# A change to a kernel

A Trainium2 kernel in raw Bass. Each change is traced through the code before it is run; then its result is given, and at the end why.

## The inputs

From the reference program:

~~~python
D_MODEL = 1024
BATCH = 1
SEQ = 128
DEPTH = 2
DEC_BATCH = 1
DEC_SEQ = 512
PAST_LEN = 128
GRID_W = 64
EPS = 1e-6
ADA_CHUNKS = 6
GLA_W = D_MODEL // 4
GLA_DK = 64
GLA_DV = 64
GLA_HEADS = GLA_W // GLA_DV
GLA_RANK = 16
GLA_NORMALIZER = 16.0
GLA_CHUNK = 64
CONV_W = D_MODEL // 4
CONV_GROUPS = 4
CONV_K = 31
HEAD_DIM = 64
ATT_W = D_MODEL // 2
ATT_HEADS = ATT_W // HEAD_DIM
ATT_KV_HEADS = 2
ATT_GROUP = ATT_HEADS // ATT_KV_HEADS
Q_BLOCK = 128
ROPE_THETA = 10000.0
MIX_W = GLA_W + CONV_W + ATT_W
IN_SIZES = (GLA_HEADS * GLA_DK, GLA_HEADS * GLA_DK, GLA_W, GLA_W, GLA_RANK, GLA_RANK,
            CONV_W, CONV_W, ATT_W, ATT_KV_HEADS * HEAD_DIM, ATT_KV_HEADS * HEAD_DIM)
IN_COLS = sum(IN_SIZES)
PEER_HEADS = 8
PEER_NKEYS = 128
PEER_EXPERTS = PEER_NKEYS * PEER_NKEYS
PEER_DKEY = 128
PEER_TOPK = 16
TOKEN_BLOCK = 128
kernel_name = 'hymba_gla_conformer_gqa_peer_diffusion_step'
~~~

The reference program's inputs, by name, type and shape:

~~~text
x_prompt: float32 [1, 128, 1024]
x_sample: float32 [1, 512, 1024]
c: float32 [1, 1024]
cache_k: float32 [1, 2, 128, 2, 64]
cache_v: float32 [1, 2, 128, 2, 64]
state_gla: float32 [1, 2, 2, 4, 64, 64]
c_ctx: float32 [1024]
ada_w: float32 [2, 1024, 6144]
ada_b: float32 [2, 6144]
norm1_g: float32 [2, 1024]
norm2_g: float32 [2, 1024]
w_in: float32 [2, 1024, 2336]
gla_a_w_f: float32 [2, 16, 256]
gla_a_b_f: float32 [2, 256]
gla_a_w_b: float32 [2, 16, 256]
gla_a_b_b: float32 [2, 256]
gla_norm_g: float32 [2, 4, 64]
conv_w: float32 [2, 31, 256]
conv_b: float32 [2, 256]
conv_norm_g: float32 [2, 256]
conv_norm_b: float32 [2, 256]
q_norm_g: float32 [2, 64]
k_norm_g: float32 [2, 64]
w_out: float32 [2, 1024, 1024]
peer_wq: float32 [2, 1024, 1024]
peer_keys: float32 [2, 8, 2, 128, 64]
peer_u: float32 [2, 16384, 1024]
peer_v: float32 [2, 16384, 1024]
~~~

## The kernel

This version passes the check below. Parts that the changes do not touch are left out, as marked.

~~~python
import numpy as np
import concourse.bass as bass
from concourse import mybir
from contextlib import ExitStack
F32 = mybir.dt.float32
U32 = mybir.dt.uint32
BF16 = mybir.dt.bfloat16
ALU = mybir.AluOpType
ACT = mybir.ActivationFunctionType
AX = mybir.AxisListType
P = 128
D = 1024
KT = D // P
DEPTH = 2
N_SAMPLE, N_PROMPT = 512, 128
NTOK = N_SAMPLE + N_PROMPT
NT = NTOK // P
NT_S = N_SAMPLE // P
# ... lines 19 to 25 left out
HEADS, TOPK, NKEYS = 8, 16, 128
# ... lines 27 to 31 left out
T = 40
C_ID, C_MEAN, C_ROT, C_DUP, C_MASK, C_COS, C_SIN, C_SCAN, C_IOTA, C_ONE, C_EYE2 = (
    0, 128, 256, 384, 640, 896, 1408, 1920, 2560, 2576, 2578)
C_END = 2642
HALF = P // 2
R_CB, R_CNG, R_CNB, R_GLG, R_ABF, R_ABB, R_QG, R_KG, R_END = 62, 64, 66, 68, 70, 72, 74, 75, 76
def group_of(t):
    return 0 if t < NT_S else 1
def build(nc, x_prompt, x_sample, c, cache_k, cache_v, state_gla, c_ctx, ada_w, ada_b, norm1_g, norm2_g,
# ... lines 41 to 44 left out
    with ctx:
        def sb(name, shape, dt=F32):
            return ctx.enter_context(nc.sbuf_tensor(name, shape, dt))
        def sem(name):
            return ctx.enter_context(nc.semaphore(name))
        CST = sb("constants", [P, C_END])
        X = sb("residual", [P, NT, D])
        MOD2 = sb("peer_modulation", [P, 3, 2, D])
        ident = CST[:, C_ID:C_ID + P]
        mean_mat = CST[:, C_MEAN:C_MEAN + P]
        rot_mat = CST[:, C_ROT:C_ROT + P]
        masks = CST[:, C_MASK:C_MASK + 256].rearrange("p (a b) -> p a b", a=2)
        cos_t = CST[:, C_COS:C_COS + N_SAMPLE]
        sin_t = CST[:, C_SIN:C_SIN + N_SAMPLE]
        scan_keep = CST[:, C_SCAN:C_SCAN + NTOK]
# ... lines 60 to 66 stand in the diff
        vec = sb("vec_columns", [P, R_END])
        eps_c = sb("eps_column", [P, 1])
        gla_w = sb("gla_gate_w", [32, 2, 256])
        e_last = sb("gla_chunk_decay", [P, 4, NCH])
# ... lines 71 to 90 left out
        w_h = sb("expert_weight", [P, 16])
        A = sb("arena", [P, 37680])
        def at(start, n):
# ... lines 94 to 105 stand in the diff
        win = [at3(16384 + 1024 * i, KT, P) for i in range(WRING)]
        SQ = at(19456, NTOK)
        SD = at(20096, NTOK)
        RT = at(20736, N_SAMPLE)
        CK = at(21248, P)
        KC = at(21376, P)
# ... lines 112 to 118 stand in the diff
        GQ = at3(29184, 2, NTOK)
        GG = at3(30464, 2, NTOK)
# ... lines 121 to 145 left out
        TMP = at(34168, D)
# ... lines 147 to 162 left out
        PS = ctx.enter_context(nc.psum_tensor("ps", [P, 8, 512], F32))
        PSF = PS[:, :, :].rearrange("p b n -> p (b n)")
        def pair(i):
            return PSF[:, 1024 * i:1024 * i + 1024]
# ... lines 167 to 176 stand in the diff
            "ot_ps", "ot_ready",
            "cx_mean", "cx_cent", "cx_sq", "cx_var", "cx_sd", "cx_ready",
            "z_ps", "z_ready", "conv_done", "ln_done", "b_ready", "ex_done", "el_ready", "qk_ready", "kk_ps",
            "kk_ready", "st_zero", "dS_ps", "st_ready", "a_ps", "atm_ready", "og_ps", "og_sq", "og_var", "og_sd",
            "mix_ps", "res_read", "res_done",
            "keys_zero", "keys_ps", "keys_ready", "ss2_done", "ms2_done", "sd2_done", "h2_ready", "h2t_ps", "h2t_ready",
            "q_ps", "q_ready", "sc_ps", "sc_now", "sc_taken", "idx_ready", "exp_done", "u_free",
# ... lines 184 to 190 stand in the diff
        v_in = [sem(f"v_in{i}") for i in range(RING)]
        step_sem = {e: sem(f"{e}_step") for e in ("dve", "act")}
        class Steps:
            def __init__(self, eng, which):
                self.eng, self.sem, self.n = eng, step_sem[which], 0
            def do(self, ins):
                self.n += 1
                ins.then_inc(self.sem, 1)
            def after(self, n):
                self.eng.wait_ge(self.sem, n)
            def link(self, ins):
                self.do(ins)
                self.after(self.n)
# ... lines 204 to 207 left out
        BLOCKS = ([(CG[:, 0, :], P, CG0), (CV[:, 0, :], P, CV0), (CG[:, 1, :], P, CG0 + P), (CV[:, 1, :], P, CV0 + P)]
                  + [(AK, P, AK0)] + [(AQ[:, j, :], P, AQ0 + P * j) for j in range(4)]
                  + [(GA, 32, GA0)]
                  + [(GK[:, j, :], P, GK0 + P * j) for j in range(2)]
# ... lines 212 to 221 stand in the diff
        STEPS = [(t, h) for t in range(NT) for h in range(8)]
        NS = len(STEPS)
# ... lines 224 to 243 left out
        N_OUT = 10
        GROUPS = range(2)
# ... lines 246 to 258 stand in the diff
                sp.dma_start(win[b % WRING][:, :, 0:w], wi[:, :, c0:c0 + w]).then_inc(win_in[b % WRING], 16)
            def load_vectors(l):
                for ct in range(2):
                    sp.dma_start(vec_rows[TAPS * ct:TAPS * ct + TAPS, :],
                                 conv_w[l, :, P * ct:P * ct + P]).then_inc(S["vec_in"], 16)
                for r, v in ((R_CB, conv_b[l]), (R_CNG, conv_norm_g[l]), (R_CNB, conv_norm_b[l]),
                             (R_GLG, gla_norm_g[l].rearrange("h e -> (h e)")), (R_ABF, gla_a_b_f[l]),
                             (R_ABB, gla_a_b_b[l])):
                    sp.dma_start(vec_rows[r:r + 2, :], v.rearrange("(a b) -> a b", a=2)).then_inc(S["vec_in"], 16)
                for r, v in ((R_QG, q_norm_g), (R_KG, k_norm_g)):
                    for half in range(2):
                        sp.dma_start(vec_rows[r:r + 1, 64 * half:64 * half + 64],
                                     v[l:l + 1, :]).then_inc(S["vec_in"], 16)
                sp.dma_start(CK, cache_k[0, l].rearrange("s h d -> s (h d)")).then_inc(S["ck_in"], 16)
            def load_rows(l, dst, first, rows, name):
                for g in GROUPS:
                    src = scratch[l, g, D * first:D * (first + rows)].rearrange("(r d) -> r d", r=rows)
                    sp.dma_start(dst[:, :, g, :], src.unsqueeze(0).to_broadcast([P, rows, D])).then_inc(S[name], 16)
# ... lines 277 to 302 stand in the diff
                sp.dma_start(w_v[:, :, 256:384], wi[:, :, AV0:AV0 + P]).then_inc(S["wv_in"], 16)
                for b in range(NB):
                    if b + WRING < NB:
                        sp.wait_ge(S["proj_ps"], NB * l + b + 1)
                        load_block(l, b + WRING)
                    if b == 0:
                        sp.wait_ge(S["ht_ps"], NT * l + NT)
                        sp.dma_start(CVAL, cache_v[0, l].rearrange("s h d -> s (h d)")).then_inc(S["misc_in"], 16)
# ... lines 311 to 328 stand in the diff
                for i in range(4):
                    for hb in range(2):
                        q = slice(64 * hb, 64 * hb + 64)
# ... lines 332 to 339 left out
            def out_project(l):
# ... lines 341 to 343 left out
                sp.dma_start(gain2, norm2_g[l:l + 1, :].to_broadcast([P, D])).then_inc(S["gain2_in"], 16)
# ... lines 345 to 349 left out
                sp.dma_start(WOUT[1], wo[:, 4:8, :]).then_inc(wout_in[1], 16)
                sp.dma_start(WQ, peer_wq[l].rearrange("(k p) n -> p k n", p=P)).then_inc(S["wq_in"], 16)
# ... lines 352 to 375 stand in the diff
                    stage(l)
            for t in range(NT):
                sp.wait_ge(S["y_ready"], NT * (DEPTH - 1) + t + 1)
                dst = y_sample[0, P * t:P * t + P, :] if t < NT_S else y_prompt[0]
                sp.dma_start(dst, X[:, t, :]).then_inc(S["out_done"], 16)
            sp.wait_ge(S["out_done"], 16 * (N_OUT * DEPTH + NT))
        @block.gpsimd
# ... lines 383 to 388 stand in the diff
                    pool.wait_ge(S["m_row_done"], WIDE)
                pool.memset(UP[:, :, :], 0.0)
                pool.wait_ge(S["vec_ready"], l + 1)
                pool.wait_ge(S["ht_ps"], NT * l + NT)
                pool.drain().then_inc(S["pad_ready"], 1)
                pool.wait_ge(S["proj_ev"], NB * l + 2)
# ... lines 395 to 415 left out
                pool.wait_ge(S["res_done"], NT * (l + 1))
                pool.wait_ge(S["ss2_done"], 2 * (l + 1))
                def gather_u(g, k):
# ... lines 419 to 421 left out
                    if n * TOPK + k >= RING:
                        pool.wait_ge(S["u_free"], n * TOPK + k + 1 - RING)
# ... lines 424 to 426 left out
                def gather_v(g, k):
                    n = T * l + g
                    if n * TOPK + k >= RING:
                        pool.wait_ge(S["v_free"], n * TOPK + k + 1 - RING)
# ... lines 431 to 442 left out
        def _(pe):
            def mm(out, lhsT, rhs, start=True, stop=True):
                return pe.matmul(out, lhsT, rhs, start=start, stop=stop)
            def wide(out, lhsT, rhs, start=True, stop=True):
# ... lines 447 to 482 stand in the diff
                    pe.wait_ge(S["sq_ready"], NU * l + u + 1)
                    if u:
                        pe.wait_ge(S["sd_ready"], NU * l + u)
                    wide(pair(0), mean_mat, SQ).then_inc(S["var_ps"], 1)
                def rotated(u):
# ... lines 488 to 490 left out
                    mm(PS[:, 2, :], rot_mat, UNITS[u][0][:, 0:N_SAMPLE]).then_inc(S["rot_ps"], 1)
                for b, (_, w, _c) in enumerate(BLOCKS):
                    pe.wait_ge(win_in[b % WRING], 16 * (len(range(b % WRING, NB, WRING)) * l + b // WRING + 1))
                    if b >= 2:
                        pe.wait_ge(S["proj_ev"], NB * l + b - 1)
                    for k in range(KT):
                        m = wide(pair(2 + b % 2)[0:w], win[b % WRING][:, k, 0:w], HT[:, k, :], k == 0, k == KT - 1)
                    m.then_inc(S["proj_ps"], 1)
# ... lines 499 to 502 left out
                    if 11 <= b < 15:
                        i = b - 11
                        if i == 0:
                            pe.wait_ge(S["misc_in"], 48 * (l + 1))
                            pe.wait_ge(S["sd_ready"], NU * (l + 1))
                            pe.wait_ge(S["proj_ev"], NB * l + 10)
                        else:
                            pe.wait_ge(S["z_ready"], 4 * l + i)
                        wide(pair(0), gla_w[:, i // 2, P * (i % 2):P * (i % 2) + P], GA).then_inc(S["z_ps"], 1)
# ... lines 512 to 517 stand in the diff
                    if i >= 2:
                        pe.wait_ge(S["p_ready"], NS * l + i - 1)
                    q = slice(64 * (h % 2), 64 * (h % 2) + 64)
# ... lines 521 to 534 left out
                def values(i):
# ... lines 536 to 540 left out
                    for s, vt in enumerate(v):
                        m = mm(PS[:, 6, 64 * h:64 * h + 64], PRT[:, i % 2, P * s:P * s + P],
                               vt[:, 64 * (h // 4):64 * (h // 4) + 64], s == 0, s == len(v) - 1)
                    m.then_inc(S["o_ps"], 1)
# ... lines 545 to 551 stand in the diff
                        m = pe.transpose(PS[:, 7, P * j:P * j + P], OTOK[:, P * j:P * j + P], ident)
                    m.then_inc(S["ot_ps"], 1)
                pe.wait_ge(S["rope_done"], NU * (l + 1))
                pe.wait_ge(S["z_ready"], 4 * (l + 1))
                pe.wait_ge(S["kout_ready"], l + 1)
                for kv in range(2):
                    dup = CST[:, C_DUP + P * kv:C_DUP + P * kv + P]
                    o = pair(kv)
                    mm(o[:, 0:512], dup, AK[:, 0:512])
                    mm(o[:, 512:640], dup, KC)
                    mm(o[:, 640:768], dup, AK[:, N_SAMPLE:NTOK]).then_inc(S["dup_ps"], 1)
# ... lines 563 to 569 left out
                pe.wait_ge(S["proj_ev"], NB * (l + 1))
# ... lines 571 to 574 left out
                for i in range(NS + 4):
# ... lines 576 to 579 left out
                    if i == 2:
# ... lines 581 to 590 stand in the diff
                        out_transposes((i - 11) // 8)
# ... lines 592 to 605 left out
            def gla(l):
                for ct in range(2):
                    wide(pair(ct), mean_mat, CX[:, ct, :]).then_inc(S["cx_mean"], 1)
# ... lines 609 to 640 left out
                for hp in range(2):
                    pe.wait_ge(S["og_sq"], 2 * l + hp + 1)
                    wide(pair(hp), mean_mat, OSQ[:, hp, :]).then_inc(S["og_var"], 1)
            def tile_transposes(l, t):
                n = NT * l + t
# ... lines 646 to 653 stand in the diff
                        m = pe.transpose(PS[:, 7, P * k:P * k + P], H2[:, t % 2, c:c + P], ident)
                    m.then_inc(S["h2t_ps"], 1)
                    pe.wait_ge(S["h2t_ready"], 2 * n + part + 1)
            def query(l, g):
                h = g % HEADS
                if T * l + g:
                    pe.wait_ge(S["q_ready"], T * l + g)
                    pe.wait_ge(S["sc_now"], T * l + g)
# ... lines 662 to 664 left out
            def key_scores(l, g):
                pe.wait_ge(S["q_ready"], T * l + g + 1)
                if T * l + g:
                    pe.wait_ge(S["sc_now"], T * l + g)
                mm(PS[:, 6, 128:384], QT, KEYS[:, g % HEADS, :]).then_inc(S["sc_ps"], 1)
            def out_project(l):
                def mix(t, half):
                    if t >= 2 and half == 0:
                        pe.wait_ge(S["res_read"], NT * l + t - 1)
                    if t == 0:
                        pe.wait_ge(wout_in[half], 16 * (l + 1))
# ... lines 676 to 688 left out
                pe.wait_ge(S["keys_ready"], l + 1)
# ... lines 690 to 701 left out
            def peer(l):
                pe.wait_ge(S["res_read"], NT * (l + 1))
                query(l, 2)
                key_scores(l, 2)
                for g in range(T):
                    t, h, n = g // HEADS, g % HEADS, T * l + g
                    if h == 0 and NT * l + t:
                        pe.wait_ge(S["acc_out"], NT * l + t)
# ... lines 710 to 719 stand in the diff
                            if k == 6:
# ... lines 721 to 723 left out
                        pe.wait_ge(S["diag_ready"], n * TOPK + k + 2)
# ... lines 725 to 751 left out
        @block.scalar
        def _(act):
# ... lines 754 to 780 stand in the diff
                    act.wait_ge(S["proj_ev"], NB * l + 4 + u + 1)
                    act.activation(SQ, UNITS[u][0], ACT.Square).then_inc(S["sq_ready"], 1)
                def deviation(u):
# ... lines 784 to 786 left out
                    act.activation(SD, pair(0)[:, 0:NTOK], ACT.Sqrt, bias=eps_c[:, 0:1]).then_inc(S["sd_ready"], 1)
                for b, (dst, w, _c) in enumerate(BLOCKS):
                    act.wait_ge(S["proj_ps"], NB * l + b + 1)
                    f = ACT.Sigmoid if b in (0, 2) else ACT.Silu if b >= NB - 2 else ACT.Copy
                    act.activation(dst, pair(2 + b % 2)[0:w, 0:NTOK], f).then_inc(S["proj_ev"], 1)
# ... lines 792 to 795 left out
                    if b >= 12:
# ... lines 797 to 799 left out
                        act.activation(LA[:, i, :], pair(0)[:, 0:NTOK], ACT.Identity, bias=vec[:, col:col + 1])\
                            .then_inc(S["z_ready"], 1)
# ... lines 802 to 807 stand in the diff
                    act.wait_ge(S["nmax_ready"], NS * l + i + 1)
# ... lines 809 to 813 left out
                    act.activation(PR[:, i % 2, 0:nk], pair(i % 2)[:, 0:nk], ACT.Exp, bias=nmax[:, i % 4:i % 4 + 1],
                                   scale=0.125, accum_out=psum_p[:, t % 2, h:h + 1]).then_inc(S["p_ready"], 1)
                def evacuate(i):
# ... lines 817 to 820 left out
                    act.activation(PRT[:, i % 2, 0:nk], pair(2)[:, 0:nk], ACT.Copy).then_inc(S["pt_act"], 1)
                def out_evacuate(t):
                    act.wait_ge(S["ot_ps"], NT * l + t + 1)
                    act.activation(MIX[:, 4:8, P * t:P * t + P], PS[:, 7, :].rearrange("p (j n) -> p j n", j=4),
                                   ACT.Copy).then_inc(S["ot_ready"], 1)
                for kv in range(2):
                    act.wait_ge(S["dup_ps"], 2 * l + kv + 1)
                    act.activation(KTD[:, kv, :], pair(kv)[:, 0:768], ACT.Copy).then_inc(S["dup_ready"], 1)
                def values_out(t):
                    act.wait_ge(S["vt_ps"], NT * l + t + 1)
                    act.activation(VT[:, t, :], PS[:, VBANK[t % 3], 0:384], ACT.Copy).then_inc(S["vt_ready"], 1)
# ... lines 832 to 834 left out
                for i in range(NS + 5):
# ... lines 836 to 841 left out
                    if i == NS + 2:
                        act.activation(LZ[:, :, :], LZ[:, :, :], ACT.Ln, bias=1.0).then_inc(S["ln_done"], 1)
# ... lines 844 to 847 left out
                    if 2 <= i < NS + 2 and i % 2 == 0:
# ... lines 849 to 856 stand in the diff
                    act.activation(CSQ[:, ct, :], CX[:, ct, :], ACT.Square).then_inc(S["cx_sq"], 1)
# ... lines 858 to 861 left out
                for i in range(4):
                    act.wait_ge(S["b_ready"], 4 * l + i + 1)
                    act.activation(QD[:, i, :], LA[:, i, :], ACT.Exp, scale=1 / 16)
# ... lines 865 to 871 stand in the diff
                        .then_inc(S["kk_ready"], 1)
# ... lines 873 to 875 left out
                for hp in range(2):
                    act.wait_ge(S["og_ps"], 2 * NT * l + NT * (hp + 1))
                    act.activation(OG[:, hp, :], pair(hp)[:, 0:NTOK], ACT.Copy)
                    act.activation(OSQ[:, hp, :], pair(hp)[:, 0:NTOK], ACT.Square).then_inc(S["og_sq"], 1)
# ... lines 880 to 883 left out
            def query_out(l, g):
# ... lines 885 to 888 left out
                act.activation(QT, PS[:, 6, 0:P], ACT.Copy).then_inc(S["q_ready"], 1)
# ... lines 890 to 903 left out
            def expert_gelu(l, g):
                act.wait_ge(S["u_free"], (T * l + g + 1) * TOPK)
                act.activation(gelu_h[:, :], act_h[:, :], ACT.Gelu).then_inc(S["gelu_done"], 1)
            def tile_out(l, t):
                for part in range(2):
                    act.wait_ge(S["h2t_ps"], 2 * (NT * l + t) + part + 1)
                    act.activation(H2T[:, 4 * part:4 * part + 4, :], PS[:, 7, :].rearrange("p (k n) -> p k n", k=4),
                                   ACT.Copy).then_inc(S["h2t_ready"], 1)
            def out_project(l):
# ... lines 913 to 915 left out
                def deviation(first, last, part):
                    act.sem_inc(S["ss2_done"], 1)
                    act.wait_ge(S["ms2_done"], 2 * l + part + 1)
                    act.activation(rms[:, first:last], rstd[:, first:last], ACT.Sqrt).then_inc(S["sd2_done"], 1)
# ... lines 920 to 926 left out
                act.activation(KEYS[64:128, :, 128:256], kv[64:128], ACT.Copy).then_inc(S["keys_ready"], 1)
# ... lines 928 to 938 left out
            def peer(l):
# ... lines 940 to 944 left out
                for g in range(T):
# ... lines 946 to 949 left out
                    for k in range(TOPK):
                        if g + 3 < T:
                            if k == 2:
                                query_out(l, g + 3)
                            if k == 7:
# ... lines 955 to 963 stand in the diff
                            .then_inc(S["diag_ready"], 1)
                    if g + 1 < T:
                        expert_gelu(l, g + 1)
                    if h == HEADS - 1:
                        act.wait_ge(S["v_free"], (n + 1) * TOPK)
                        if NT * l + t:
                            act.wait_ge(S["y_ready"], NT * l + t)
                        act.activation(TMP, pair(2), ACT.Copy).then_inc(S["turned_out"], 1)
                        act.wait_ge(S["acc_ps"], NT * l + t + 1)
                        act.activation(TMP, pair(0), ACT.Copy).then_inc(S["acc_out"], 1)
# ... lines 974 to 983 left out
        @block.vector
        def _(dve):
            st = Steps(dve, "dve")
# ... lines 987 to 997 stand in the diff
                st.after(st.n)
            def project(l):
                dve.wait_ge(S["ss_done"], l + 1)
# ... lines 1001 to 1015 stand in the diff
                        for o, n, q in SEGS:
                            st.after(st.n - 1)
# ... lines 1018 to 1023 left out
                dve.wait_ge(S["ht_ps"], NT * (l + 1))
                dve.wait_ge(S["proj_ev"], NB * l + 4)
# ... lines 1026 to 1028 left out
                for u, (src, g) in enumerate(UNITS):
                    dve.wait_ge(S["sd_ready"], NU * l + u + 1)
                    st.link(dve.reciprocal(SD, SD))
                    stt(src, src, vec[:, g:g + 1], SD, ALU.mult, ALU.mult).then_inc(S["n_ready"], 1)
# ... lines 1033 to 1036 left out
                    tt(s5, s5, RT, ALU.add).then_inc(S["rope_done"], 1)
# ... lines 1038 to 1143 left out
            def route(l, g):
# ... lines 1145 to 1173 left out
                if n >= LIVE:
                    dve.wait_ge(S["v_free"], (n - LIVE + 1) * TOPK)
# ... lines 1176 to 1178 left out
            def head_dots(l, g):
                n = T * l + g
                for k in range(TOPK):
# ... lines 1182 to 1184 left out
                    dve.tensor_tensor_reduce(out=UR[:, k % RING, :], in0=UR[:, k % RING, :], in1=pair(1),
                                             scale=1.0, scalar=0.0, op0=ALU.mult, op1=ALU.add,
                                             accum_out=act_h[:, k:k + 1]).then_inc(S["u_free"], 1)
# ... lines 1188 to 1193 left out
            def residual(l, t):
                dve.wait_ge(S["acc_out"], NT * l + t + 1)
                st.link(tt(TMP, TMP, MOD2[:, 2, group_of(t), :], ALU.mult))
                tt(X[:, t, :], X[:, t, :], TMP, ALU.add).then_inc(S["y_ready"], 1)
# ... lines 1198 to 1204 stand in the diff
                def reciprocal_rms(first, last, part):
                    dve.wait_ge(S["ss2_done"], 2 * l + part + 1)
                    ts(rstd[:, first:last], sumsq[:, 1, first:last], 1.0 / D, EPS, ALU.mult, ALU.add)\
# ... lines 1208 to 1210 left out
                dve.wait_ge(S["gain2_in"], 16 * (l + 1))
                dve.wait_ge(S["mod2_in"], 32 * (l + 1))
                scale_gain(MOD2, gain2)
                dve.wait_ge(S["gate_in"], 32 * (l + 1))
# ... lines 1215 to 1256 left out
    same = p[:, None] // CHUNK == p[None, :] // CHUNK
# ... lines 1258 to 1292 left out
~~~

## The check

Each version is built for the chip and then run in the instruction-level simulator with its race detector on. The run must end, and the outputs must be finite and agree with the reference within bounds. A version can fail by a data race, a semaphore race, a deadlock, NaN or inf, wrong values, a read of memory that it has not written, or a refusal by the build. The simulator fills memory that was never written with NaN and refuses most reads of bytes that still belong to an earlier tile. The race detector takes semaphore waits and drains, with what follows from them, as order. Queue order serves between TensorE's matmuls and transposes, except in the row-tile case below; on another engine it does not order a compute instruction's write after an earlier compute instruction's read, whatever the distance. It also counts as data races, when nothing orders them, two engines on one PSUM bank and 32-partition quadrant, reads included; two matmuls from different row tiles of one tiling mode into one bank and quadrant; and two Pool instructions in which different Q7 cores both read or both write the same 16 partitions, the cores being counted from each operand's start partition. A wait on an engine's compute instruction covers its earlier compute instructions. Most reads of SBUF or PSUM bytes last written under another tensor's name are refused, padding included.

## Change 1, to the kernel above

~~~diff
--- before.py
+++ after.py
@@ -60,7 +60,9 @@
         iota16 = CST[:, C_IOTA:C_IOTA + 16]
         eye2 = CST[:, C_EYE2:C_EYE2 + HALF]
         cond = sb("cond", [P, 2, KT])
-        cond_s = sb("cond_silu", [P, KT, 2])
+        cond_s = sb("cond_silu", [P, KT, 32])
+        mod_col = sb("modulation_columns", [P, DEPTH, 2 * KT, 2])
+        gain_col = sb("gain_columns", [P, DEPTH, KT])
         sumsq = sb("sumsq", [P, 2, 8])
         rms = sb("rms", [P, 8])
         rstd = sb("rstd", [P, 8])
@@ -94,12 +96,12 @@
             return A[:, start:start + n]
         def at3(start, a, b):
             return A[:, start:start + a * b].rearrange("p (a b) -> p a b", a=a)
-        MOD1 = A[:, 0:6144].rearrange("p (r g d) -> p r g d", r=3, g=2)
-        wide_slab = [at3(i, KT, 512) for i in (21504, 25600, 6144, 13312)]
-        m_row = A[0:2, 29696:31744]
-        ada_bias = A[0:2, 31744:33792]
-        ada_slab = [at3(35192 + 1152 * i, KT + 1, P) for i in range(2)]
-        m_chunk = A[0:2, 37496:37624]
+        GATE1 = at3(4096, 2, D)
+        wide_slab = [at3(i, KT, 512) for i in (0, 21504, 25600, 29696)]
+        m_first = at3(33800, 4, P)
+        ada_bias = A[0:1, 34320:36368]
+        ada_slab = [at3(i, KT + 1, 256) for i in (35192, 2560)]
+        m_chunk = at(37496, P)
         HT = at3(6144, KT, NTOK)
         hbuf = at3(11264, 2, D)
         w_v = at3(13312, KT, 384)
@@ -112,7 +114,6 @@
         CV = at3(21504, 2, NTOK)
         CG = at3(22784, 2, NTOK)
         AQ = at3(24064, 4, NTOK)
-        gain1 = at(33144, D)
         AK = at(26624, NTOK)
         GA = A[0:32, 27264:27904]
         GK = at3(27904, 2, NTOK)
@@ -167,10 +168,10 @@
         def zp(i):
             return pair((i + 2) % 4)
         S = {n: sem(n) for n in (
-            "const_in", "cond_in", "x_in", "adab_in", "gain1_in", "gain2_in", "mod_in", "gate_in", "mod2_in", "vec_in",
+            "const_in", "cond_in", "x_in", "adab_in", "gain1_in", "gain2_in", "gate_in", "mod2_in", "vec_in",
             "wv_in", "ck_in", "misc_in", "st_in", "keys_in", "wq_in",
-            "cond_ready", "m_ps", "m_row_done", "mod_out",
-            "ss_done", "ms_done", "sd_done", "h_ready", "ht_ps", "ht_ready", "vec_ps", "vec_ready", "proj_ps",
+            "cond_zero", "cond_ready", "m_ps", "m_row_done", "mod_out", "mc_ps", "mc_done", "mc_ready",
+            "ss_done", "ms_done", "sd_done", "h_ready", "ht_ps", "ht_act", "ht_dve", "vec_ps", "vec_ready", "proj_ps",
             "proj_ev", "vt_ps", "vt_ready", "kc_ps", "kc_ready", "sq_ready", "var_ps", "sd_ready", "n_ready",
             "rot_ps", "rope_done", "kout_ps", "kout_ready", "pad_ready",
             "dup_ps", "dup_ready", "s_ps", "nmax_ready", "p_ready", "pt_ps", "pt_act", "pt_dve", "o_ps", "o_ready",
@@ -184,7 +185,7 @@
             "v_free", "gelu_done", "w_ready", "diag_ready", "turned_out", "acc_ps", "acc_out", "y_ready", "zeros_ready",
             "out_done", "phase")}
         wide_in = [sem(f"wide_in{i}") for i in range(4)]
-        slab_in = [sem(f"slab_in{i}") for i in range(2)]
+        slab_in = sem("slab_in")
         win_in = [sem(f"win_in{i}") for i in range(WRING)]
         wout_in = [sem(f"wout_in{i}") for i in range(2)]
         u_in = [sem(f"u_in{i}") for i in range(RING)]
@@ -212,10 +213,19 @@
                   + [(GQ[:, j, :], P, GQ0 + P * j) for j in range(2)]
                   + [(GG[:, j, :], P, GG0 + P * j) for j in range(2)])
         NB = len(BLOCKS)
-        M_BLOCKS = 6 * KT
         WIDE = 4
-        LATE = M_BLOCKS - 4 * WIDE
-        M_EXPERTS = WIDE + LATE
+        CHUNKS = [(0, 512 * n) for n in range(WIDE, 12)] + [(1, 512 * n) for n in range(12)]
+        NC = len(CHUNKS)
+        COLS = range(8, 8 + WIDE)
+        FIRST_MOD = 3
+        def stored(n):
+            return n - len([c for c in COLS if c < n])
+        def in_project(b):
+            return b - FIRST_MOD if FIRST_MOD <= b < NB else None
+        IN_PROJECT = NB - FIRST_MOD
+        def in_attention(i):
+            n = IN_PROJECT + (i - 2) // 4
+            return n if i >= 2 and i % 4 == 2 and n < NC else None
         scratch = nc.dram_tensor("modulation_rows", (DEPTH, 2, 6 * D), F32, kind="Internal").ap()
         UNITS = [(AK, R_KG)] + [(AQ[:, j, :], R_QG) for j in range(4)]
         NU = len(UNITS)
@@ -246,13 +256,23 @@
         block = ctx.enter_context(nc.Block())
         @block.sync
         def _(sp):
-            def load_slab(l, c0, slot):
+            def load_chunk(n):
+                l, c0 = CHUNKS[n]
                 aw = ada_w[l].rearrange("(p k) n -> p k n", p=P)
-                sp.dma_start(ada_slab[slot][:, 0:KT, :], aw[:, :, bass.ds(c0, P)]).then_inc(slab_in[slot], 16)
-                sp.dma_start(ada_slab[slot][0:1, KT, :], ada_b[l:l + 1, bass.ds(c0, P)]).then_inc(slab_in[slot], 16)
-            def store_rows(l, done, c0):
-                sp.wait_ge(S["m_row_done"], done)
-                sp.dma_start(scratch[l, :, bass.ds(c0, P)], m_chunk).then_inc(S["mod_out"], 16)
+                for half in range(2):
+                    c = bass.ds(c0 + 256 * half, 256)
+                    sp.dma_start(ada_slab[half][:, 0:KT, :], aw[:, :, c]).then_inc(slab_in, 16)
+                    sp.dma_start(ada_slab[half][0:1, KT, :], ada_b[l:l + 1, c]).then_inc(slab_in, 16)
+            def chunk_done(n):
+                sp.wait_ge(S["m_ps"], WIDE + n + 1)
+                if n + 1 < NC:
+                    load_chunk(n + 1)
+                if n not in COLS:
+                    l, c0 = CHUNKS[n]
+                    sp.wait_ge(S["m_row_done"], WIDE + n + 1)
+                    for j in range(4):
+                        sp.dma_start(scratch[l, :, bass.ds(c0 + P * j, P)], m_chunk[32 * j:32 * j + 2, :])\
+                            .then_inc(S["mod_out"], 16)
             def load_block(l, b):
                 _, w, c0 = BLOCKS[b]
                 wi = w_in[l].rearrange("(k p) n -> p k n", p=P)
@@ -277,26 +297,23 @@
             def start():
                 for g, v in enumerate((c[0], c_ctx)):
                     sp.dma_start(cond[:, g, :], v.rearrange("(p k) -> p k", p=P)).then_inc(S["cond_in"], 16)
+                sp.dma_start(X[:, 0:NT_S, :], x_sample[0].rearrange("(t p) d -> p t d", p=P)).then_inc(S["x_in"], 16)
+                sp.dma_start(X[:, NT_S, :], x_prompt[0]).then_inc(S["x_in"], 16)
+                sp.dma_start(CST[:, :], consts).then_inc(S["const_in"], 16)
                 aw = ada_w[0].rearrange("(p k) n -> p k n", p=P)
                 for n in range(WIDE):
                     sp.dma_start(wide_slab[n], aw[:, :, 512 * n:512 * n + 512]).then_inc(wide_in[n], 16)
-                sp.dma_start(ada_bias, ada_b[0:1, 0:2 * D].to_broadcast([2, 2 * D])).then_inc(S["adab_in"], 16)
-                sp.dma_start(X[:, 0:NT_S, :], x_sample[0].rearrange("(t p) d -> p t d", p=P)).then_inc(S["x_in"], 16)
-                sp.dma_start(X[:, NT_S, :], x_prompt[0]).then_inc(S["x_in"], 16)
-                sp.dma_start(CST[:, :], consts).then_inc(S["const_in"], 16)
-                sp.wait_ge(S["m_row_done"], WIDE)
-                sp.dma_start(scratch[0, :, 0:2 * D], m_row).then_inc(S["mod_out"], 16)
-                load_vectors(0)
-                sp.dma_start(gain1, norm1_g[0:1, :].to_broadcast([P, D])).then_inc(S["gain1_in"], 16)
-                sp.wait_ge(S["mod_out"], 16)
-                load_rows(0, MOD1[:, 0:2], 0, 2, "mod_in")
+                    if n == 0:
+                        sp.dma_start(ada_bias, ada_b[0:1, 0:2 * D]).then_inc(S["adab_in"], 16)
+                for l in range(DEPTH):
+                    sp.dma_start(gain_col[:, l, :], norm1_g[l].rearrange("(k p) -> p k", p=P),
+                                 allow_slow_non_contiguous=True).then_inc(S["gain1_in"], 16)
                 for b in range(WRING):
                     load_block(0, b)
+                sp.wait_ge(S["m_ps"], WIDE)
+                load_vectors(0)
             def project(l):
-                if l == 0:
-                    for n in range(2):
-                        load_slab(0, 512 * WIDE + P * n, n)
-                else:
+                if l:
                     sp.wait_ge(S["phase"], 4 * PH * l)
                 wi = w_in[l].rearrange("(k p) n -> p k n", p=P)
                 sp.dma_start(w_v[:, :, 0:256], wi[:, :, GV0:GV0 + 256]).then_inc(S["wv_in"], 16)
@@ -311,18 +328,20 @@
                         sp.wait_ge(S["zeros_ready"], 1)
                         for dr, w in enumerate((gla_a_w_f, gla_a_w_b)):
                             sp.dma_start(gla_w[16 * dr:16 * dr + 16, dr, :], w[l]).then_inc(S["misc_in"], 16)
+                    if l == 0 and b == 1:
+                        load_chunk(0)
+                    if l == 0 and in_project(b) is not None:
+                        chunk_done(in_project(b))
                 sp.wait_ge(S["kout_ready"], l + 1)
                 sp.dma_start(new_k[0, l].rearrange("s h d -> s (h d)"), KOUT).then_inc(S["out_done"], 16)
                 sp.wait_ge(S["vt_ready"], NT * (l + 1))
                 sp.dma_start(new_v[0, l].rearrange("s h d -> s (h d)"), VT[:, NT_S, 256:384])\
                     .then_inc(S["out_done"], 16)
                 if l == 0:
-                    for n in range(LATE):
-                        store_rows(0, WIDE + n + 1, 512 * WIDE + P * n)
-                        if n + 2 < LATE:
-                            load_slab(0, 512 * WIDE + P * (n + 2), n % 2)
-                    sp.wait_ge(S["mod_out"], 16 * (1 + LATE))
-                load_rows(l, MOD1[:, 2:3], 2, 1, "gate_in")
+                    for n in range(IN_PROJECT, NC):
+                        chunk_done(n)
+                    sp.wait_ge(S["mod_out"], 64 * stored(NC))
+                load_rows(l, GATE1.unsqueeze(1), 2, 1, "gate_in")
                 load_rows(l, MOD2[:, :, :, :], 3, 3, "mod2_in")
             def gla(l):
                 sp.wait_ge(S["st_zero"], l + 1)
@@ -352,24 +371,10 @@
             def peer(l):
                 if l + 1 == DEPTH:
                     return
-                sp.wait_ge(S["res_done"], NT * (l + 1))
-                for n in range(2):
-                    load_slab(l + 1, P * n, n)
-                with sp.Fori(0, M_BLOCKS // 2 - 1) as i:
-                    for j in range(2):
-                        store_rows(l + 1, M_EXPERTS + 2 * i + j + 1, i * (2 * P) + P * j)
-                        load_slab(l + 1, i * (2 * P) + P * (j + 2), j)
-                for n in (M_BLOCKS - 2, M_BLOCKS - 1):
-                    store_rows(l + 1, M_EXPERTS + n + 1, P * n)
-                sp.wait_ge(S["keys_ready"], l + 1)
-                sp.dma_start(gain1, norm1_g[l + 1:l + 2, :].to_broadcast([P, D])).then_inc(S["gain1_in"], 16)
                 sp.wait_ge(S["q_ps"], HEADS * NT * (l + 1))
                 for b in range(WRING):
                     load_block(l + 1, b)
                 load_vectors(l + 1)
-                sp.wait_ge(S["mod_out"], 16 * (1 + LATE + M_BLOCKS))
-                sp.wait_ge(S["u_free"], TOPK * T * (l + 1))
-                load_rows(l + 1, MOD1[:, 0:2], 0, 2, "mod_in")
             start()
             for l in range(DEPTH):
                 for stage in (project, gla, out_project, peer):
@@ -383,6 +388,7 @@
         def _(pool):
             u_rows = peer_u.rearrange("l e d -> (l e) d")
             v_rows = peer_v.rearrange("l e d -> (l e) d")
+            pool.memset(cond_s[:, :, :], 0.0).then_inc(S["cond_zero"], 1)
             pool.memset(gla_w[:, :, :], 0.0).then_inc(S["zeros_ready"], 1)
             for l in range(DEPTH):
                 if l == 0:
@@ -447,36 +453,62 @@
                 mm(out[:, 0:512], lhsT, rhs[:, 0:512], start, stop)
                 return mm(out[:, 512:NTOK], lhsT, rhs[:, 512:NTOK], start, stop)
             def start():
+                pe.wait_ge(S["const_in"], 16)
+                for t in range(2):
+                    h_transposes(0, t)
                 pe.wait_ge(S["cond_ready"], 2)
+                pe.wait_ge(S["adab_in"], 16)
                 for n in range(WIDE):
                     pe.wait_ge(wide_in[n], 16)
-                    if n >= 2:
-                        pe.wait_ge(S["m_row_done"], n - 1)
                     for k in range(KT):
-                        m = mm(PS[0:2, n % 2, :], cond_s[:, k, :], wide_slab[n][:, k, :], k == 0, k == KT - 1)
+                        for j in range(4):
+                            mm(PS[32 * j:32 * j + 32, 4 + n, 0:P], cond_s[:, k, :], wide_slab[n][:, k, P * j:P * j + P],
+                               k == 0, False)
+                    for j in range(4):
+                        m = mm(PS[32 * j:32 * j + 2, 4 + n, 0:P], CST[0:1, C_ONE:C_ONE + 2],
+                               ada_bias[:, 512 * n + P * j:512 * n + P * j + P], False, True)
                     m.then_inc(S["m_ps"], 1)
-                pe.wait_ge(S["m_row_done"], WIDE)
-                pe.wait_ge(S["const_in"], 16)
-            def mod_block(bank, slot, loads, done):
-                pe.wait_ge(slab_in[slot], loads)
-                pe.wait_ge(S["m_row_done"], done)
+                for n in range(WIDE):
+                    pe.wait_ge(S["m_row_done"], n + 1)
+                    turn_rows(m_first[:, n, :], 4 + n)
+            def turn_rows(rows_of, bank):
+                for j in range(4):
+                    q = slice(32 * j, 32 * j + 2)
+                    m = mm(PS[:, bank, 256 + 2 * j:258 + 2 * j], rows_of[q, :], CST[q, C_ID + 32 * j:C_ID + 32 * j + 2])
+                m.then_inc(S["mc_ps"], 1)
+            def mod_chunk(bank, n):
+                pe.wait_ge(slab_in, 64 * (n + 1))
+                pe.wait_ge(S["m_row_done"], WIDE + n)
+                if n - 1 in COLS:
+                    turn_rows(m_chunk, bank)
+                    pe.wait_ge(S["mc_done"], n - COLS[0])
                 for k in range(KT):
-                    mm(PS[0:2, bank, 0:P], cond_s[:, k, :], ada_slab[slot][:, k, :], k == 0, False)
-                mm(PS[0:2, bank, 0:P], CST[0:1, C_ONE:C_ONE + 2], ada_slab[slot][0:1, KT, :], False, True)\
-                    .then_inc(S["m_ps"], 1)
+                    for j in range(4):
+                        mm(PS[32 * j:32 * j + 32, bank, 0:P], cond_s[:, k, :],
+                           ada_slab[j // 2][:, k, P * (j % 2):P * (j % 2) + P], k == 0, False)
+                for j in range(4):
+                    m = mm(PS[32 * j:32 * j + 2, bank, 0:P], CST[0:1, C_ONE:C_ONE + 2],
+                           ada_slab[j // 2][0:1, KT, P * (j % 2):P * (j % 2) + P], False, True)
+                m.then_inc(S["m_ps"], 1)
+            def h_transposes(l, t):
+                pe.wait_ge(S["h_ready"], NT * l + t + 1)
+                if t >= 2:
+                    pe.wait_ge(S["ht_act"], NT * l + t - 1)
+                    pe.wait_ge(S["ht_dve"], NT * l + t - 1)
+                for k in range(KT):
+                    m = pe.transpose(pair(t % 2)[:, P * k:P * k + P], hbuf[:, t % 2, P * k:P * k + P], ident)
+                m.then_inc(S["ht_ps"], 1)
             def project(l):
                 pe.wait_ge(S["vec_in"], 16 * 12 * (l + 1))
+                if l == 0:
+                    pe.wait_ge(S["mc_ready"], 1)
                 pe.transpose(PS[:, 4, 0:R_END], vec_rows, CST[0:R_END, C_ID:C_ID + R_END]).then_inc(S["vec_ps"], 1)
                 pe.wait_ge(S["ck_in"], 16 * (l + 1))
                 pe.transpose(PS[:, 5, 0:P], CK, ident).then_inc(S["kc_ps"], 1)
-                for t in range(NT):
-                    pe.wait_ge(S["h_ready"], NT * l + t + 1)
-                    if t >= 2:
-                        pe.wait_ge(S["ht_ready"], NT * l + t - 1)
-                    for k in range(KT):
-                        m = pe.transpose(pair(t % 2)[:, P * k:P * k + P], hbuf[:, t % 2, P * k:P * k + P], ident)
-                    m.then_inc(S["ht_ps"], 1)
-                pe.wait_ge(S["ht_ready"], NT * l + NT)
+                for t in range(0 if l else 2, NT):
+                    h_transposes(l, t)
+                pe.wait_ge(S["ht_act"], NT * l + NT)
+                pe.wait_ge(S["ht_dve"], NT * l + NT)
                 pe.wait_ge(S["vec_ready"], l + 1)
                 pe.wait_ge(S["kc_ready"], l + 1)
                 def variance(u):
@@ -512,6 +544,8 @@
                     if b == 13:
                         pe.wait_ge(S["rope_done"], NU * (l + 1))
                         pe.transpose(PS[:, 2, 0:P], AK[:, N_SAMPLE:NTOK], ident).then_inc(S["kout_ps"], 1)
+                    if l == 0 and in_project(b) is not None:
+                        mod_chunk(3, in_project(b))
             def attention(l):
                 def scores(i):
                     t, h = STEPS[i]
@@ -545,7 +579,7 @@
                 def out_transposes(t):
                     pe.wait_ge(S["o_ready"], NT * l + t + 1)
                     if l == 0:
-                        pe.wait_ge(S["m_row_done"], WIDE + min(LATE, 8 * t + 11))
+                        pe.wait_ge(S["m_row_done"], WIDE + min(NC, IN_PROJECT + (8 * t + 9) // 4 + 1))
                     if t:
                         pe.wait_ge(S["ot_ready"], NT * l + t)
                     for j in range(4):
@@ -581,10 +615,10 @@
                         pe.wait_ge(S["vt_ready"], NT * (l + 1))
                     if 2 <= i < NS + 2:
                         transposes(i - 2)
-                    if l == 0 and 0 <= i - 1 < LATE:
-                        if i >= 12 and i % 8 == 4:
+                    if l == 0 and in_attention(i) is not None:
+                        if i >= 12:
                             pe.wait_ge(S["ot_ready"], (i - 12) // 8 + 1)
-                        mod_block(7, (i - 1) % 2, 32 * ((i + 1) // 2), WIDE + i - 1)
+                        mod_chunk(7, in_attention(i))
                     if 3 <= i < NS + 3:
                         values(i - 3)
                     if i >= 11 and i % 8 == 3:
@@ -646,8 +680,6 @@
                 pe.wait_ge(S["h2_ready"], n + 1)
                 if t:
                     pe.wait_ge(S["sc_now"], HEADS * n)
-                    if l == 0:
-                        pe.wait_ge(S["m_row_done"], M_EXPERTS + min(12 * (t - 1) + 10, 12 * t))
                 for part in range(2):
                     for k in range(4):
                         c = P * (4 * part + k)
@@ -710,10 +742,6 @@
                     if h == HEADS - 3 and t + 1 < NT:
                         tile_transposes(l, t + 1)
                     for k in range(0, TOPK, 2):
-                        if l == 0 and t < 4 and h < 6 and k in (4, 14):
-                            j = k // 10
-                            block = 12 * t + 2 * h + j
-                            mod_block(7, j, 32 * (LATE // 2 + block // 2 + 1), M_EXPERTS + block)
                         if g + 3 < T:
                             if k == 0:
                                 query(l, g + 3)
@@ -754,27 +782,47 @@
             st = Steps(act, "act")
             def start():
                 act.wait_ge(S["cond_in"], 32)
+                act.wait_ge(S["cond_zero"], 1)
                 for group in GROUPS:
                     act.activation(cond_s[:, :, group], cond[:, group, :], ACT.Silu).then_inc(S["cond_ready"], 1)
                 act.wait_ge(S["x_in"], 32)
-            def mod_rows(bank, done, stored):
-                act.wait_ge(S["m_ps"], done + 1)
-                act.wait_ge(S["mod_out"], stored)
-                act.activation(m_chunk, PS[0:2, bank, 0:P], ACT.Copy).then_inc(S["m_row_done"], 1)
+            def mod_rows(bank, n):
+                if n - 1 in COLS:
+                    c = n - 1 - COLS[0]
+                    act.wait_ge(S["mc_ps"], WIDE + c + 1)
+                    act.activation(mod_col[:, 1, 4 * c:4 * c + 4, :],
+                                   PS[:, bank, 256:264].rearrange("p (j g) -> p j g", j=4), ACT.Copy)\
+                        .then_inc(S["mc_done"], 1)
+                act.wait_ge(S["m_ps"], WIDE + n + 1)
+                act.wait_ge(S["mod_out"], 64 * stored(n))
+                act.activation(m_chunk, PS[:, bank, 0:P], ACT.Copy).then_inc(S["m_row_done"], 1)
             def project(l):
                 for t in range(NT):
                     st.link(act.activation(hbuf[:, t % 2, :], X[:, t, :], ACT.Square, accum_out=sumsq[:, 0, t:t + 1]))
                 act.sem_inc(S["ss_done"], 1)
                 act.wait_ge(S["ms_done"], l + 1)
                 act.activation(rms[:, 0:NT], rstd[:, 0:NT], ACT.Sqrt).then_inc(S["sd_done"], 1)
-                act.wait_ge(S["vec_ps"], l + 1)
-                act.activation(vec[:, :], PS[:, 4, 0:R_END], ACT.Copy).then_inc(S["vec_ready"], 1)
-                act.wait_ge(S["kc_ps"], l + 1)
-                act.activation(KC, PS[:, 5, 0:P], ACT.Copy).then_inc(S["kc_ready"], 1)
-                for t in range(NT):
+                def h_out(t):
+                    act.wait_ge(S["mc_ready"], l + 1)
                     act.wait_ge(S["ht_ps"], NT * l + t + 1)
-                    act.activation(HT[:, :, P * t:P * t + P], pair(t % 2).rearrange("p (k n) -> p k n", k=KT),
-                                   ACT.Copy).then_inc(S["ht_ready"], 1)
+                    for k in range(KT // 2):
+                        c = mod_col[:, l, :, group_of(t)]
+                        m = act.activation(HT[:, k, P * t:P * t + P], pair(t % 2)[:, P * k:P * k + P], ACT.Identity,
+                                           bias=c[:, k:k + 1], scale=c[:, KT + k:KT + k + 1])
+                    m.then_inc(S["ht_act"], 1)
+                def vectors_out():
+                    act.wait_ge(S["vec_ps"], l + 1)
+                    act.activation(vec[:, :], PS[:, 4, 0:R_END], ACT.Copy).then_inc(S["vec_ready"], 1)
+                    act.wait_ge(S["kc_ps"], l + 1)
+                    act.activation(KC, PS[:, 5, 0:P], ACT.Copy).then_inc(S["kc_ready"], 1)
+                if l:
+                    vectors_out()
+                for t in range(2):
+                    h_out(t)
+                if l == 0:
+                    vectors_out()
+                for t in range(2, NT):
+                    h_out(t)
                 def square(u):
                     if u:
                         act.wait_ge(S["var_ps"], NU * l + u)
@@ -802,6 +850,8 @@
                     if b == 14:
                         act.wait_ge(S["kout_ps"], l + 1)
                         act.activation(KOUT, PS[:, 2, 0:P], ACT.Copy).then_inc(S["kout_ready"], 1)
+                    if l == 0 and in_project(b) is not None:
+                        mod_rows(3, in_project(b))
             def attention(l):
                 def softmax(i):
                     t, h = STEPS[i]
@@ -849,8 +899,8 @@
                         evacuate(i - 2)
                     if i >= 12 and i % 8 == 4:
                         out_evacuate((i - 12) // 8)
-                    if l == 0 and 0 <= i - 1 < LATE:
-                        mod_rows(7, WIDE + i - 1, 16 * i)
+                    if l == 0 and in_attention(i) is not None:
+                        mod_rows(7, in_attention(i))
             def gla(l):
                 for ct in range(2):
                     act.wait_ge(S["cx_cent"], 2 * l + ct + 1)
@@ -865,7 +915,7 @@
                     act.activation(KD[:, i, :], LA[:, i, :], ACT.Exp, scale=-1 / 16)
                     act.activation(KK[:, i, :], KK[:, i, :], ACT.Exp, scale=1 / 16).then_inc(S["ex_done"], 1)
                 act.activation(e_last[:, :, :], e_last[:, :, :], ACT.Exp, scale=1 / 16).then_inc(S["el_ready"], 1)
-                act.wait_ge(S["mod_out"], 16 * (1 + LATE))
+                act.wait_ge(S["mod_out"], 64 * stored(NC))
                 for i in range(4):
                     act.wait_ge(S["kk_ps"], 4 * l + i + 1)
                     act.activation(KKT[:, i, :, :], zp(i)[:, 0:NTOK].rearrange("p (t f) -> p t f", t=NT), ACT.Copy)\
@@ -955,9 +1005,6 @@
                                 scores_out(l, g + 3)
                             if k == 13:
                                 gate_exp(l, g + 3)
-                        if l == 0 and t < 4 and h < 6 and k in (6, 15):
-                            block = 12 * t + 2 * h + k // 10
-                            mod_rows(7, M_EXPERTS + block, 16 * (1 + LATE + block))
                         if n * TOPK + k >= DIAGS:
                             act.wait_ge(S["v_free"], n * TOPK + k + 1 - DIAGS)
                         act.activation(DG[:, k % DIAGS, :], eye2, ACT.Copy, scale=w_h[:, k:k + 1])\
@@ -987,11 +1034,6 @@
             tt, stt, ts = dve.tensor_tensor, dve.scalar_tensor_tensor, dve.tensor_scalar
             def start():
                 dve.memset(eps_c[:, :], EPS)
-                dve.wait_ge(S["adab_in"], 16)
-                for n in range(WIDE):
-                    dve.wait_ge(S["m_ps"], n + 1)
-                    w = slice(512 * n, 512 * n + 512)
-                    tt(m_row[:, w], PS[0:2, n % 2, :], ada_bias[:, w], ALU.add).then_inc(S["m_row_done"], 1)
             def scale_gain(mod, gain):
                 for g in GROUPS:
                     st.do(stt(mod[:, 1, g, :], mod[:, 1, g, :], 1.0, gain, ALU.add, ALU.mult))
@@ -1001,15 +1043,38 @@
                 ts(rstd[:, 0:NT], sumsq[:, 0, 0:NT], 1.0 / D, EPS, ALU.mult, ALU.add).then_inc(S["ms_done"], 1)
                 dve.wait_ge(S["sd_done"], l + 1)
                 st.link(dve.reciprocal(rstd[:, 0:NT], rms[:, 0:NT]))
-                dve.wait_ge(S["gain1_in"], 16 * (l + 1))
-                dve.wait_ge(S["mod_in"], 32 * (l + 1))
-                scale_gain(MOD1, gain1)
-                for t in range(NT):
+                def scaled(t):
                     if t >= 2:
                         dve.wait_ge(S["ht_ps"], NT * l + t - 1)
-                    g = group_of(t)
-                    st.link(stt(hbuf[:, t % 2, :], X[:, t, :], rstd[:, t:t + 1], MOD1[:, 1, g, :], ALU.mult, ALU.mult))
-                    tt(hbuf[:, t % 2, :], hbuf[:, t % 2, :], MOD1[:, 0, g, :], ALU.add).then_inc(S["h_ready"], 1)
+                    ts(hbuf[:, t % 2, :], X[:, t, :], rstd[:, t:t + 1], None, ALU.mult).then_inc(S["h_ready"], 1)
+                def h_out(t):
+                    dve.wait_ge(S["ht_ps"], NT * l + t + 1)
+                    c = mod_col[:, l, :, group_of(t)]
+                    for k in range(KT // 2, KT):
+                        m = ts(HT[:, k, P * t:P * t + P], pair(t % 2)[:, P * k:P * k + P], c[:, KT + k:KT + k + 1],
+                               c[:, k:k + 1], ALU.mult, ALU.add)
+                    m.then_inc(S["ht_dve"], 1)
+                for t in range(2):
+                    scaled(t)
+                if l == 0:
+                    for n in range(WIDE):
+                        dve.wait_ge(S["m_ps"], n + 1)
+                        dve.tensor_copy(m_first[:, n, :], PS[:, 4 + n, 0:P]).then_inc(S["m_row_done"], 1)
+                    for n in range(WIDE):
+                        dve.wait_ge(S["mc_ps"], n + 1)
+                        st.do(dve.tensor_copy(mod_col[:, 0, 4 * n:4 * n + 4, :],
+                                              PS[:, 4 + n, 256:264].rearrange("p (j g) -> p j g", j=4)))
+                    st.after(st.n)
+                    dve.wait_ge(S["gain1_in"], 16 * DEPTH)
+                else:
+                    dve.wait_ge(S["mc_done"], WIDE)
+                scale = mod_col[:, l, KT:2 * KT, :]
+                st.link(stt(scale, scale, 1.0, gain_col[:, l, :].unsqueeze(2).to_broadcast([P, KT, 2]), ALU.add, ALU.mult))
+                dve.sem_inc(S["mc_ready"], 1)
+                for t in range(NT):
+                    h_out(t)
+                    if t + 2 < NT:
+                        scaled(t + 2)
                 def convolve(first, last):
                     for j in range(first, last):
                         w = vec[:, TAPS + j:TAPS + j + 1]
@@ -1198,7 +1263,7 @@
             def out_project(l):
                 def gated_residual(t):
                     dve.wait_ge(S["mix_ps"], NT * l + t + 1)
-                    tt(TMP, pair(t % 2), MOD1[:, 2, group_of(t), :], ALU.mult).then_inc(S["res_read"], 1)
+                    tt(TMP, pair(t % 2), GATE1[:, group_of(t), :], ALU.mult).then_inc(S["res_read"], 1)
                     dve.wait_ge(S["res_read"], NT * l + t + 1)
                     tt(X[:, t, :], X[:, t, :], TMP, ALU.add).then_inc(S["res_done"], 1)
                     dve.wait_ge(S["res_done"], NT * l + t + 1)
~~~

### Trace

1. Hunks in order.
- `cond_s` grows to [P,KT,32]; `mod_col` and `gain_col` are new.
- Arena: `MOD1` becomes `GATE1`; wide slabs move to 0, 21504, 25600 and 29696; `m_first`, `ada_bias`, `ada_slab` and `m_chunk` change; `gain1` goes.
- Semaphores: `mod_in` and `ht_ready` go; `cond_zero`, `mc_ps`, `mc_done`, `mc_ready`, `ht_act` and `ht_dve` come; `slab_in` becomes one semaphore.
- Constants: `CHUNKS`, `COLS`, `in_project` and `in_attention` are added.
- SP: `load_chunk` and `chunk_done` replace the slab and store helpers; the layer-1 modulation loads leave `peer`.
- Pool: a memset of `cond_s`.
- PE: column-tiled modulation matmuls into banks 4 to 7, 3 and 7; `turn_rows`; `h_transposes`.
- ACT: `mod_rows` rewritten; half of `h_out`.
- DVE: the other half of `h_out`; copies into `m_first` and `mod_col`; `GATE1` in `gated_residual`.

2. Arena extents. Slab 0 is 0..4096, slabs 1 to 3 cover 21504..33792, `m_first` is 33800..34312, `ada_bias` 34320..36368, HT 6144..11264, hbuf 11264..13312. The first-phase buffers are disjoint. `ada_slab[0]` is 35192..37496, over `ada_bias`; `ada_slab[1]` is 2560..4864, over slab 0 and the front of GATE1. `load_chunk(0)` is issued after `sp.wait_ge(S["m_ps"], WIDE)`, so the bias and slab readers have finished. GATE1 is loaded after `mod_out` reaches `64 * stored(NC)`, past the last slab use. These reuses are ordered. The place of `vec_rows` is left out.

3. `cond_s` columns 2..31: is anything unwritten read? `pool.memset(cond_s[:, :, :], 0.0)` increments `cond_zero`, ACT waits for it, and PE waits `cond_ready` 2. All 32 stationary columns are defined, so all 128 partitions of each modulation bank are written before `dve.tensor_copy(m_first[:, n, :], PS[:, 4 + n, 0:P])`.

4. Start matmuls, n=0: `PS[32 * j:32 * j + 32, 4, 0:P]` for j=0..3, K=128. The four outputs lie in four quadrants, and start at k=0 clears bank × quadrant only, as the Trainium skill's PSUM page states. The bias matmuls have K=1 on partition 0, hence always the first row tile, into quadrant j. No two different row tiles of one mode meet there: K=128 spans the whole height, and the K=1 ones share one row tile.

5. `turn_rows(m_first[:, 0, :], 4)`: the code is `q = slice(32 * j, 32 * j + 2)`, `mm(PS[:, bank, 256 + 2 * j:258 + 2 * j], rows_of[q, :], CST[q, ...])`. For j=0, lhsT is partitions 0..1, for j=1 32..33, for j=2 64..65, for j=3 96..97. The stationary operand is [2,128], so each output covers all 128 partitions, with columns 256..257, 258..259, 260..261 and 262..263 of bank 4.

The row tile follows from the start partition of lhsT and rhs (the Trainium skill, TensorE page). With K=2 the starts 32 and 96 admit only a 32-row tile, so j=1 and j=3 at least are distinct row tiles of one mode, 32 rows by 128 columns. They write the same bank and all four quadrants. Do disjoint columns help? The skill's PSUM page says different row tiles may not access one bank at the same time, and reports error 1004 or silently wrong sums in one bank × quadrant; the check counts bank and quadrant, not address. Does anything order them? Only the last carries `.then_inc(S["mc_ps"], 1)`, and no wait stands between loop trips. Queue order between TensorE instructions is excepted across row tiles. Nothing closes this.

6. Is that call reached? PE start waits `const_in`, then `h_ready` 1 and 2. DVE `scaled(0)` and `scaled(1)` need `sd_done`, which ACT gives after squaring X; none depends on PE. Then `cond_ready`, `adab_in` and `wide_in` come from DMAs and ACT. DVE next copies banks 4..7 and raises `m_row_done` to 1..4, each meeting `pe.wait_ge(S["m_row_done"], n + 1)`. So `turn_rows` runs four times at the very start, and no deadlock precedes it.

7. PE against DVE there: while PE turns in bank 4, DVE may copy bank 5; the banks differ. DVE reads bank 4 again after `mc_ps` 1. `vec_ps` reuses bank 4 after `mc_ready`, which follows the DVE copies. Ordered.

8. `h_out` split: ACT takes k=0..3, columns 0..511 of the pair, one bank; DVE takes k=4..7, the next bank. `h_transposes` waits both `ht_act` and `ht_dve` for t-2. No bank is shared. Scale and bias operands are [P,1] columns of `mod_col`, legal on both engines.

9. Later chunks. `BLOCKS` totals 4+1+4+1+2+2+2=16 from the printed lines, though lines 212 onward are only partly printed as context. With 16, IN_PROJECT=13, NC=20, and b=3..15 gives chunks 0..12; i=2,6,...,26 gives 13..19. Chunks 9..12 call `turn_rows(m_chunk, 3)`, the same row-tile pattern in bank 3. The matmuls after it wait `mc_done`, n=9 for 1 and n=12 for 4. ACT waits `mc_ps` 5 and increments `mc_done` before waiting `m_ps`: no cycle.

10. Bank 7 in attention: `out_transposes(0)` at i=11 waits `WIDE + 13 + 9 // 4 + 1`, three attention chunks, issued at i=2, 6 and 10. At i=14 PE waits `ot_ready` 1, which ACT produces at i=12. At t=1, i=19, five chunks are required and i=2..18 gives five. The counts agree.

11. `slab_in` is a single semaphore for four DMAs per chunk; the wait is for the full 64 × (n+1), and chunk n+1 loads only after `m_ps` for chunk n, so partial counts cannot be mistaken. `mod_out` likewise waits whole chunks: `stored(9)` is 8 and gives 512.

12. Weighing: values, counts and space follow through in the printed lines. The fault of step 5 is unconditional, occurs before the first projection, and no semaphore separates the four matmuls. The forecast is a data race, two TensorE writes from different row tiles into bank 4 of the same quadrants in `turn_rows`.

Verdict before the run: it fails with a data race (chance of passing: 8 in 100).

### Result

The version failed with a data race.

~~~text
PsumBankConflict: PSUM bank conflict (core 0): PE WRITE(ps) and the earlier PE WRITE(ps) both use PSUM bank 4, partitions 0-31, and nothing orders them: the earlier instruction is PE instruction #161 and engine PE is only synchronized with PE instructions through #52. PSUM collision: two Tensor Engine matmuls from different row tiles (stationary operands at SBUF partitions 0 and 32, tiling mode 32x128) write the same PSUM bank quadrant (partitions 0-127 and 0-127) without ordering. The PE array runs different row tiles of one tiling mode concurrently; on trn2 this is NRT error 1004 (PSUM_COLLISION) at 4 or more fp32 columns per matmul and silently wrong sums at 1-2 columns.
Prior Instruction I-11254 :  PE Matmult wait:S[m_row_done]>=1 out=[dt.float32@ps_set+2304:[[4096, 128], [1, 2]]] in=[dt.float32@constants_set:[[2642, 2], [1, 2]], dt.float32@arena_set+33800:[[37680, 2], [1, 128]]] start_tensor_calc=True stop_tensor_calc=True tile_size=(32, 128) tile_position=(0, 0) 
Current Instruction I-11255 :  PE Matmult out=[dt.float32@ps_set+2306:[[4096, 128], [1, 2]]] in=[dt.float32@constants_set+84576:[[2642, 2], [1, 2]], dt.float32@arena_set+1239560:[[37680, 2], [1, 128]]] start_tensor_calc=True stop_tensor_calc=True tile_size=(32, 128) tile_position=(32, 0) 
~~~

## Trying a fix

Step 5 found this fault: I-11254 and I-11255 are j=0 and j=1 of the first `turn_rows` call, stationary operands at partitions 0 and 32, mode 32x128, bank 4. Full-height operands with identity columns 32j and 32j+1 remove the row tiles, for `m_chunk` too.

~~~diff
--- before.py
+++ after.py
@@ -474,6 +474,5 @@
             def turn_rows(rows_of, bank):
                 for j in range(4):
-                    q = slice(32 * j, 32 * j + 2)
-                    m = mm(PS[:, bank, 256 + 2 * j:258 + 2 * j], rows_of[q, :], CST[q, C_ID + 32 * j:C_ID + 32 * j + 2])
+                    m = mm(PS[:, bank, 256 + 2 * j:258 + 2 * j], rows_of, CST[:, C_ID + 32 * j:C_ID + 32 * j + 2])
                 m.then_inc(S["mc_ps"], 1)
             def mod_chunk(bank, n):
~~~

All four matmuls now have K=128, so queue order holds between them. The identity columns select partitions 32j and 32j+1, and the other partitions are finite because 32 zero-padded columns of `cond_s` are multiplied. Columns, semaphores and space do not change. The first run stopped at the start, so a later hidden fault, for example an arena overlap with a left-out buffer, is the main risk. Chance of passing: 80 in 100.

The patched version failed with a data race.

~~~text
PsumBankConflict: PSUM bank conflict (core 0): Activation READ(ps) and the earlier PE WRITE(ps) both use PSUM bank 3, partitions 0-31, and nothing orders them: the earlier instruction is PE instruction #972 and engine Activation is only synchronized with PE instructions through #966. Two engines may not access one 2048-byte PSUM bank within the same 32-partition quadrant at the same time, reads included and whether or not their bytes overlap (here partitions 0-127 on PE and 0-127 on Activation): the bank is one single-ported RAM per partition and the hardware does not arbitrate. On trn2 the NEFF runs to completion and NRT reports TRAINIUM_NC_ERROR_TYPE_PSUM_COLLISION (NRT_EXEC_COMPLETED_WITH_ERR, code 1004), a colliding read can return corrupted data and a colliding Activation or DVE write is mostly dropped; measured for every pairing of a PE write, an Activation read or write and a DVE read or write in one block, clean across quadrants and across banks. Order the two with a semaphore wait, or put them on different banks. (neuron-cc's scheduler fences such pairs, in a pass concourse 
~~~

### A second try, on top of the first

The row-tile fault is gone; this bank 3 fault was hidden behind it. Lines 499 to 502 are left out, so the match is likely, not certain: PE #966 is the last bias matmul of `mod_chunk(3, 12)`, whose `m_ps` releases the copy in `mod_rows(3, 12)`. The six `dup` matmuls follow, so #972 is the sixth, `o[:, 640:768]` in `pair(1)`, hence bank 3; the fifth, `o[:, 512:640]`, is there too. PE waits there for `rope_done`, `z_ready` and `kout_ready`, all raised before ACT makes that copy. The change put thirteen chunks into bank 3 without a closing wait. Before `dup`, PE needs `m_row_done` at WIDE + IN_PROJECT = 17. In front of the loop the wait also guards later attention writes. Bank 7 has its wait in `out_transposes`.

~~~diff
--- before.py
+++ after.py
@@ -588,4 +588,6 @@
                 pe.wait_ge(S["z_ready"], 4 * (l + 1))
                 pe.wait_ge(S["kout_ready"], l + 1)
+                if l == 0:
+                    pe.wait_ge(S["m_row_done"], WIDE + IN_PROJECT)
                 for kv in range(2):
                     dup = CST[:, C_DUP + P * kv:C_DUP + P * kv + P]
~~~

The wait puts the last bank 3 copy before both `dup` writes to that bank. It cannot deadlock: `mod_rows(3, 12)` needs `m_ps` 17, already raised, and `mod_out` 64 * 8 from SP stores that wait on nothing in attention. The count 17 is reached before chunk 13. The remaining risk is another hidden fault in attention or in reused arena space, where many lines are left out. Chance of passing: 82 in 100.

The patched version passed the check.

The check now passes, which bears out both causes; the patched version was not run on a chip. The match of #966 and #972 rested on left-out lines 499 to 502, as the second try said. Both faults are cured and the change is kept. The wait stands before `kv=0`, which writes banks 0 and 1 only, so that pair's overlap with the bank 3 copy is given up; placed before `kv=1`, it would order enough.

## Why change 1 failed

The deciding rule, in the message and the Trainium skill's PSUM page, is that software must order the writes of different row tiles of one tiling mode to one bank and quadrant; disjoint columns do not help. Before the change no turning matmuls stood here: modulation matmuls used K=128, or K=1 from partition 0, so they never met from different row tiles. A chip would be harmed: at two columns the skill gives silently wrong sums.

The second fault falls under the rule for two engines: a TensorE write and a ScalarE read of one bank and quadrant need a wait between them, whether or not their bytes overlap. Before the change `project` used no bank 3 for modulation. Its printed transposes into `pair(1)` were followed by `pe.wait_ge(S["ht_ready"], NT * l + NT)`, which covered ACT's reads.

The trace in hindsight. Step 5 decided the first fault, with the right cause. The first result settles that K=2 at start 0 also gets a 32-row tile, which step 5 had left open.

Step 9 is false where it says of `BLOCKS` that "lines 212 onward are only partly printed": the whole list is printed, and it does give 16 blocks. It rightly names the same row-tile pattern in bank 3 for chunks 9 to 12; the patched version mends it through `turn_rows` itself.

Omitted: step 9 follows chunk 12 into bank 3 but not the later `kv=1` matmuls into `pair(1)`. `z_ready` is incremented at b=15 before `mod_rows(3, 12)`, so it does not cover that read. The second run reported that race, so step 5's fault was not the only one.

To carry over. When small-K matmuls slice their operands at 32-partition steps, check whether two from different row tiles of one tiling mode, with no wait between them, write the same PSUM bank and quadrant: distinct columns and queue order do not separate row tiles. When a bank gains a new user, check that its last reader is covered by the next writer's wait.
